# A change to a kernel

A Trainium2 kernel in raw Bass. Each change is traced through the code before it is run; then its result is given, and at the end why.

## The inputs

From the reference program:

~~~python
D_MODEL = 1024
BATCH = 1
SEQ = 256
DEPTH = 1
MEM_TOKENS = 256
EPS = 1e-6
MLA_HEADS = 8
MLA_NOPE = 64
MLA_ROPE = 32
MLA_V = 64
MLA_Q_RANK = 256
MLA_KV_RANK = 128
ROPE_BASE = 10000.0
Q_BLOCK = 128
HY_WIDTH = D_MODEL - MLA_HEADS * MLA_V
HY_ORDER = 2
HY_DIRS = 2
HY_BANDS = 16
HY_EMB = 1 + 2 * HY_BANDS
HY_FFN = 64
HY_TARGET = 1e-2
HY_FAST_PCT = 0.3
HY_SLOW_PCT = 1.5
OFF_Q = 0
OFF_KV = OFF_Q + MLA_Q_RANK
OFF_KR = OFF_KV + MLA_KV_RANK
OFF_HY = OFF_KR + MLA_ROPE
IN_COLS = OFF_HY + 3 * HY_WIDTH
MEM_HEADS = 4
MEM_HEAD_DIM = D_MODEL // MEM_HEADS
N_GROUPS = 4
EXPERTS_PER_GROUP = 8
TOP_K_IN_GROUP = 2
D_EXPERT = 256
D_MIX = D_MODEL
D_LRU = D_MIX // 2
D_ATTN = D_MIX - D_LRU
N_LRU_BLOCKS = 8
LRU_BLOCK = D_LRU // N_LRU_BLOCKS
CONV_WIDTH = 4
LRU_C = 8.0
N_HEADS = 8
HEAD_DIM = D_ATTN // N_HEADS
MOBA_BLOCK = 256
MOBA_TOPK = 3
Q_CHUNK = 32
REL_BUCKETS = 32
REL_MAX_DIST = 128
N_EXPERTS = N_GROUPS * EXPERTS_PER_GROUP
EXPERT_TOPK = 2
MOE_ROWS = 128
N_MOD = 6
def setup_inputs(seed=0):
    out = dict(first_inputs(seed))
    for name, value in second_inputs(seed + 1).items():
        if name != "x":
            out[name + "_2"] = value
    return out
def setup_inputs(seed=0):
    import zlib
    import numpy as np
    out = dict(_drawn_inputs(seed))
    spreads = {}
    factors = {'q_norm_g': 2.975,
     'hy_freq': 5.737,
     'attn_out_g': 3.166,
     'hy_out_g': 2.954,
     'cross_norm_g': 8.0,
     'mem_norm_g': 5.685,
     'ffn_norm_g': 3.702,
     'b_route_group': 7.656,
     'b_route_expert': 4.25,
     'final_norm_g': 20.798,
     'b_ada_2': 3.617,
     'conv_b_2': 8.0,
     'w_gate_a_2': 3.259,
     'b_gate_a_2': 64.0,
     'b_gate_x_2': 23.312,
     'rel_bias_2': 2.814,
     'norm_lru_g_2': 94.589,
     'norm_attn_g_2': 79.118,
     'ln1_b_2': 2.69,
     'b_router_group_2': 38.42,
     'b_router_expert_2': 60.756,
     'ln2_b_2': 2.76}
    for name, (base, spread) in spreads.items():
        noise = np.random.default_rng([zlib.crc32(name.encode()), seed]).standard_normal(out[name].shape)
        drawn = base * np.exp(spread * noise) if base else spread * noise
        out[name] = __import__('jax').numpy.asarray(drawn.astype(out[name].dtype))
    for name, factor in factors.items():
        out[name] = (out[name] * factor).astype(out[name].dtype)
    return out
~~~

## The kernel

This version passes the check below. Parts that the changes do not touch are left out, as marked.

~~~python
import itertools
from contextlib import ExitStack
import concourse.bass as bass
import numpy as np
from concourse import mybir
F32 = mybir.dt.float32
F32R = mybir.dt.float32r
I32 = mybir.dt.int32
ALU = mybir.AluOpType
ACT = mybir.ActivationFunctionType
AXX = mybir.AxisListType.X
P = 128
S = 256
D = 1024
KD = D // P
TT = S // P
# ... lines 17 to 20 left out
ORDER = 2
# ... lines 22 to 24 left out
NE = G * EPG
FE = 256
NPAIR = 2 * S
WIN = {1: 32, 2: 64}
PAD = 64
SORTED = NPAIR + PAD
NX = {b: NPAIR // w for b, w in WIN.items()}
XSTART, XEXPERT, XCOUNT, XRANK = NE, NE + 16, NE + 32, NE + 40
RING = 4
SLOT = 3 * KD * FE
# ... lines 35 to 50 left out
COL_AT, _n = {}, 0
# ... lines 52 to 57 left out
TAB_AT, _n = {}, 0
# ... lines 59 to 125 left out
UNITS = [("filt", 2048 + 2048 + 512 + 64 + 256 + 64 + 64), ("lat", KD * LAT), ("hy0", KD * HW), ("hy1", KD * HW), ("hy2", KD * HW),
         ("ada0", 4096), ("mla", 2 * H1 * P + H1 * NOPE + H1 * VD)] \
    + [(f"ada{i}", 4096) for i in range(1, 7)] \
    + [(n, 4096) for n in ("mk0", "mk1", "mv0", "mv1", "wo0", "wo1", "ada7", "mq0", "mq1", "mo0", "mo1", "ada8",
                           "ada9")]
# ... lines 131 to 137 stand in the diff
FEAT = S + 2 * FFN
STAGES = [("f1", 1, (1,)), ("hT", 4, (6, 7, 2, 4)), ("lat", 2, (3, 0)), ("f2", 1, (5,)), ("f3_0", 4, (1, 6, 7, 2)),
          ("f3_1", 4, (4, 3, 0, 5)), ("hy0", 2, (1, 6)), ("sp0", 5, (7, 2, 4, 3, 0)), ("sp1", 5, (2, 5, 3, 0, 7)),
          ("hy1", 2, (4, 5)), ("hyT0", 2, (1, 6)), ("latT", 2, (7, 0)), ("ada0", 1, (1,)), ("hy2", 2), ("hyT1", 2),
          ("uq", 4), ("uk", 4), ("uv", 2), ("hyT2", 2)]
STAGES += [("sc0", 1), ("sc1", 1), ("zs0", 4)]
for _h in range(H1):
    STAGES += [(f"pT{_h}", 1)] + ([(f"sc{_h + 2}", 1)] if _h + 2 < H1 else []) + ([("adac6", 1)] if _h == 5 else []) + [(f"pv{_h}", 1)]
    if _h == 2:
        STAGES += [("cv0", 2)]
    if _h == 5:
        STAGES += [("zs1", 4)]
STAGES += [("memT", 4), ("cv1", 2), ("mk", 4), ("mv", 4), ("mixT", 4), ("wo", 4), ("ada7", 1), ("cT", 4), ("adac7", 1), ("mq", 4),
# ... lines 151 to 164 stand in the diff
           ("ga", 2, (5, 6)), ("gx", 2, (7, 0)), ("ak", 2, (1, 2)), ("g1r", 2, (3, 4))]
STAGES += [("yl", 2, (6, 7)), ("av", 2, (4, 5)), ("as0", 1, (0,)), ("as1", 1, (1,))]
for _h in range(H1):
    STAGES += [(f"aT{_h}", 1, (2,))] + ([(f"as{_h + 2}", 1, (_h % 2,))] if _h + 2 < H1 else [])
    STAGES += {0: [("lss", 1, (5,))], 1: [("wpa0", 2, (6, 7))], 4: [("wpa1", 2, (6, 7))],
               6: [("wpb0", 1, (1,)), ("wpb1", 2, (4, 5))], 7: [("asa", 1, (0,))]}.get(_h, [])
    STAGES += [(f"ap{_h // 2}", 1, ((3, 4, 5, 3)[_h // 2],))] if _h % 2 == 0 else []
STAGES += [("wpc0", 1, (2,)), ("ass", 1, (0,))]
STAGES += _moe_stages(2)
PLACE_AT, _n, _used = {}, 0, [0] * 8
BESIDE_ADA = (2, 3, 4, 5, 6, 7, 0)
_cycle = BESIDE_ADA
for _name, _w, *_at in STAGES:
    if _name == "zs1":
        _cycle, _n = tuple(range(8)), _b + 1
    for _j in range(_w):
        _b = _at[0][_j] if _at else _cycle[(_n + _j) % len(_cycle)]
        PLACE_AT[_name, _j] = (_b, _used[_b])
        _used[_b] += 1
    _n += 0 if _at else _w
# ... lines 185 to 193 stand in the diff
SPLIT = ["lat", "hy0", "hy1", "hy2", "mk0", "mk1", "mv0", "mv1", "wo0", "wo1", "mq0", "mq1", "mo0", "mo1",
         "win0", "win2", "win3", "win1", "win4", "wp0", "wp1"]
CHUNKS = KD // 2
PARTS = [(_s, _c) for _s in SPLIT[:-3] for _c in range(CHUNKS)] \
    + [(_s, _c) for _s, _c0 in (("win4", 0), ("wp0", 0), ("win4", 2), ("wp1", 0), ("wp0", 2), ("wp1", 2)) for _c in (_c0, _c0 + 1)]
# ... lines 199 to 204 left out
def upto(order, tag, t=None):
    n = 0
    for name, w in order:
        if name == tag:
            return n + (w if t is None else t + 1)
        n += w
    raise KeyError(tag)
def two_blocks(nc, A, out):
    ctx = ExitStack()
    with ctx:
# ... lines 215 to 217 left out
        def sem(name):
            if name not in made:
                made[name] = ctx.enter_context(nc.semaphore(name))
            return made[name]
        tab = sb("tab", [P, NTAB])
        col = sb("col", [P, NCOL])
        X = sb("X", [P, TT, D])
        ROW = sb("ROW", [P, TT * D])
# ... lines 226 to 233 left out
        with ExitStack() as again:
            def twice(name, shape):
                return again.enter_context(nc.sbuf_tensor(name, shape, F32))
            ring = twice("ring", [P, RING, SLOT])
            HTf = twice("HT", [P, KD * S])
            XNf = twice("XN", [P, TT * D])
            arena = twice("arena", [P, AR])
        rounded = {t.name: sb(t.name + "_r", shape, F32R)
                   for t, shape in ((ring, [P, RING, SLOT]), (HTf, [P, KD * S]), (XNf, [P, TT * D]), (arena, [P, AR]))}
# ... lines 243 to 246 left out
        HT = three(HTf[:, :], KD)
        XN = three(XNf[:, :], TT)
        def T(name, rows=P):
# ... lines 250 to 258 left out
        def area(at, n):
            assert at + n <= AR
            return arena[:, at:at + n]
# ... lines 262 to 276 left out
        skip_z = three(area(12288, 1024), TT)
        prod = three(area(13312, 1024), TT)
        still = area(12288, 384)
# ... lines 280 to 295 left out
        at = 2 * KD * SORTED
# ... lines 297 to 316 left out
        xn_high = three(area(KD * SORTED + NPAIR, 2048), TT)
        xn_low = three(area(KD * SORTED + NPAIR + 2048, 2048), TT)
        diag2, g2half = three(HTf[:, 0:1024], KD), HTf[:, 1024:1536]
        oneh, relb, brow = area(at + 5632, 512), area(at + 5504, H1), area(at + 6144, 512)
        turned = area(0, S)
        route_at = at + 6656
# ... lines 323 to 335 left out
        def place(stage, j):
            return PLACE_AT[stage, j]
        taken = [0] * 8
        def take(pe, stage, j=0):
            b, use = place(stage, j)
            assert use == taken[b], (stage, j, taken)
            taken[b] += 1
            if use:
                pe.wait_ge(sem(f"bank_free{b}"), use)
            return bank[b]
        def full(last, stage, j=0):
            last.then_inc(sem(f"bank_full{place(stage, j)[0]}"), 1)
        def got(eng, stage, j=0):
            b, use = place(stage, j)
            eng.wait_ge(sem(f"bank_full{b}"), use + 1)
            return bank[b]
        def free(last, stage, j=0):
            last.then_inc(sem(f"bank_free{place(stage, j)[0]}"), 1)
        def ready(eng, stage, j=0):
            b, use = place(stage, j)
            eng.wait_ge(sem(f"bank_free{b}"), use + 1)
        def expert_banks(b):
            return [bank[i] for i in EXPERT[b]]
        def slot(i):
            return i % RING
        def arrived(eng, name):
            i = PLACE[name]
            eng.wait_ge(sem(f"slot_full{slot(i)}"), 16 * (i // RING + 1))
            return ring[:, slot(i), :]
        def vacated(sp, i):
            prev = i - RING
            if prev < 0:
# ... lines 368 to 374 stand in the diff
                sp.wait_ge(sem("ada_done"), ADA_DONE[name])
                return
            stage, j = LAST[name]
            b, use = place(stage, j)
            sp.wait_ge(sem(f"bank_full{b}"), use + 1)
# ... lines 380 to 384 left out
        def part_at(name, c):
            cols = (dict(UNITS + UNITS2)[name]) // KD
            u = ring[:, slot(PLACE[name]), :]
# ... lines 388 to 403 left out
        def low(dve, name, chunks):
            for c in chunks:
                dve.wait_ge(sem("w_high"), chunks_to(name, c))
# ... lines 407 to 413 stand in the diff
        ssq_o, rstd_o = stat(4), stat(4)
        ssq_c, rstd_c = stat(4), stat(2)
# ... lines 416 to 426 left out
        sum_z, half_z, mean_z, ssq_z = [{at: bn_[at[0]][at[1]][:, q:q + 1] for at in MEANS} for q in (9, 8, 10, 11)]
# ... lines 428 to 444 left out
        pos_both = route(4)
        pos1, pos2 = pos_both[:, 0:2], pos_both[:, 2:4]
# ... lines 447 to 453 stand in the diff
        @block.sync
        def _(sp):
            def load(i, src, width):
                vacated(sp, i)
                sp.dma_start(ring[:, slot(i), 0:width], src).then_inc(sem(f"slot_full{slot(i)}"), 16)
# ... lines 459 to 489 stand in the diff
                        sp.dma_start(ring[:, s, 0:GU], src[:, 0:GU]).then_inc(sem(f"slot_full{s}"), 16)
                        sp.wait_ge(sem(f"down_done{b + 1}"), e0 + (r - RING + 1))
                        sp.dma_start(ring[:, s, GU:SLOT], src[:, GU:SLOT]).then_inc(sem(f"slot_down{q}"), 16)
                s = slot(base + b)
                sp.wait_ge(sem("routed"), b + 1)
                if b == 1:
                    e = sp.value_load(tabi[0:1, XEXPERT:XEXPERT + 1], min_val=0, max_val=NE - 1)
                    src = w[bass.ds(e, 1)].rearrange("a p f -> p (a f)")
                    sp.wait_ge(sem("gu_done2"), NE - RING + 1)
                    sp.dma_start(ring[:, slot(base), 0:GU], src[:, 0:GU]).then_inc(sem(f"slot_full{slot(base)}"), 16)
# ... lines 500 to 506 stand in the diff
                        sp.wait_ge(sem(f"extra_down{b + 1}"), j + 1)
                        sp.dma_start(ring[:, s, :], w[bass.ds(e, 1)].rearrange("a p f -> p (a f)")
                                     ).then_inc(sem(f"extra_w{b + 1}"), 16)
                return n
            at = dict(UNITS)["filt"] - FEAT
            for t in range(TT):
                sp.dma_start(X[:, t, :], A["x"][t * P:(t + 1) * P, :]).then_inc(sem(f"x_in{t}"), 16)
            sp.dma_start(tab[:, 0:P], A["tab"][:, 0:P]).then_inc(sem("tab"), 16)
            sp.dma_start(col[:, :], A["col"]).then_inc(sem("tab"), 16)
            sp.dma_start(ring[:, slot(0), at:at + FEAT], A["filt"][:, at:at + FEAT]).then_inc(sem("feat"), 16)
            load(PLACE["lat"], A["lat"], dict(UNITS)["lat"])
            sp.wait_ge(sem("tab"), 32)
            sp.dma_start(tab[:, P:NTAB], A["tab"][:, P:NTAB]).then_inc(sem("tab"), 16)
            sp.dma_start(ring[:, slot(0), 0:at], A["filt"][:, 0:at]).then_inc(sem(f"slot_full{slot(0)}"), 16)
            sp.dma_start(dft, A["dft"]).then_inc(sem("dft"), 16)
            early = ("hy0", "hy1", "ada0", "mla", "hy2")
            for name, width in [(n, dict(UNITS)[n]) for n in early] + UNITS[2 + len(early):]:
                load(PLACE[name], A[name], width)
                if name == "hy0":
                    sp.dma_start(ROW[:, 1024:2048], bass.AP(A["hy_skip"].tensor, 0, [[0, P], [1, ORDER * HW]])
                                 ).then_inc(sem("skip"), 16)
            n = experts(0)
            for i, (name, width) in enumerate(UNITS2):
                if slot(MOE_AT[0] + RUNG[0] + i) == slot(MOE_AT[0]) and i < RING:
                    sp.wait_ge(sem("extra_down1"), n + 1)
                load(MOE_AT[0] + RUNG[0] + i, A[name], width)
            experts(1)
            for t in range(TT):
                for u in range(2):
                    sp.wait_ge(sem("x_end"), 2 * t + u + 1)
                    sp.dma_start(out[t * P:(t + 1) * P, u * 512:(u + 1) * 512], X[:, t, u * 512:(u + 1) * 512]
# ... lines 538 to 540 left out
        def _(pe):
            mm, tr = nc.tensor.matmul, nc.tensor.transpose
            def occupy(stage, j, n, w=ident, x=T("iota")[:, 0:256]):
                b, use = place(stage, j)
                if use:
                    pe.wait_ge(sem(f"bank_free{b}"), use)
                for _ in range(n):
                    mm(bank[b][:, 0:256], w, x, start=True, stop=True)
# ... lines 549 to 610 left out
            pe.wait_ge(sem("still"), 1)
# ... lines 612 to 663 left out
            def ada(i):
                first, end = ADA_SETS[i]
# ... lines 666 to 677 left out
            def ada_col(i):
                first, end = ADA_SETS[i]
                n = end - first
                ready(pe, f"ada{first}")
                ps = take(pe, f"adac{i}")
                rows = stack.rearrange("p (h i) -> p h i", h=2)[:, :, 0:n] if n > 1 else ones[:, 0:1]
                w = 2 * n if n > 1 else 1
                for c in range(4):
                    last = mm(ps[:, w * c:w * c + w], ada_sum(i)[:, c * P:(c + 1) * P], rows, start=True, stop=True)
                full(last, f"adac{i}")
# ... lines 688 to 781 left out
            for j in range(4):
# ... lines 783 to 789 left out
                full(last, "mixT", j)
            token_out("wo", ["wo0", "wo1"], HT, low_m, banks_of("mixT"))
            ada(7)
            occupy("cT", 0, 3)
            transposed("cT", XN, KD, "xn_c")
            ada_col(7)
            channel_out("mq", ["mq0", "mq1"], HT, low_m, banks_of("cT"))
            occupy("xs0", 0, 2)
# ... lines 798 to 808 left out
            occupy("xT0", 0, 3)
# ... lines 810 to 821 left out
            ada(8)
            occupy("mo", 0, 2)
            token_out("mo", ["mo0", "mo1"], oT, low_m, [(f"xv{h}", 0) for h in range(XH)])
            ada(9)
# ... lines 826 to 834 left out
                return last
            def moe(b):
# ... lines 837 to 844 stand in the diff
                    ready(pe, f"rT{b}", k // 2)
                    g = 64 * (k % 2)
# ... lines 847 to 849 left out
                full(last, f"rt{b}")
                ps = take(pe, f"rl{b}")
                ready(pe, f"rt{b}")
# ... lines 853 to 855 left out
                full(last, f"rl{b}")
                if b == 1:
                    ada_col(9)
                acc = {}
                def start_sum(js):
                    for j in js:
                        acc[j] = take(pe, f"sct{b}", j)
                        mm(acc[j][:, :], ident if b == 1 else alpha, X[:, j // 2, (j % 2) * 512:(j % 2 + 1) * 512],
                           start=True, stop=False)
                if b == 2:
                    pe.wait_ge(sem("diag2"), 1)
                    start_sum((0, 1))
                    occupy("cnt2", 0, 2)
# ... lines 869 to 875 stand in the diff
                mm(ps[:, NE:2 * NE], T("tri"), M12[:, 1, :], start=True, stop=False)
# ... lines 877 to 885 stand in the diff
                                  start=t + i == 0, stop=t + i == TT)
                    if t:
                        full(last, f"gx{b}", k)
                gx = [take(pe, f"gx{b}", k) for k in range(3)]
# ... lines 890 to 894 left out
                for k in range(3, KD):
                    gx.append(take(pe, f"gx{b}", k))
# ... lines 897 to 906 left out
                for k in range(KD):
                    ready(pe, f"gx{b}", k)
# ... lines 909 to 911 left out
                def halves(w):
                    return w[:, 0:GU // 2], w[:, GU // 2:GU]
# ... lines 914 to 930 left out
                def down(w, hb=hb, d_bank=d_bank):
                    for f in range(2):
                        for half in range(2):
                            o = f * D + half * 512
# ... lines 935 to 938 left out
                def last_to_tokens():
# ... lines 940 to 943 left out
                    for t in range(TT):
                        for h in range(2):
                            rows = slice(64 * h, 64 * h + 64)
                            mm(acc[2 * t + h][:, :], R(onto[b][rows, i, t * P:(t + 1) * P]), R(y_last[rows, :]),
                               start=False, stop=False)
                    pe.wait_ge(sem(f"y_low{b}"), NE - 1 + b)
                    for t in range(TT):
                        for h in range(2):
                            rows = slice(64 * h, 64 * h + 64)
                            full(mm(acc[2 * t + h][:, :], R(onto[b][rows, i, t * P:(t + 1) * P]), R(y_last_low[rows, :]),
                                    start=False, stop=True), f"sct{b}", 2 * t + h)
                def to_tokens(i):
                    for u in (y_high, y_low):
                        for t in range(TT):
                            for h in range(2):
                                rows = slice(64 * h, 64 * h + 64)
                                last = mm(acc[2 * t + h][:, :], R(onto[b][rows, i, t * P:(t + 1) * P]), R(u[rows, :]),
                                          start=False, stop=False)
# ... lines 962 to 983 stand in the diff
                    if 1 not in first:
                        if isinstance(e, int) and e == 1:
                            ready(pe, f"slots{b}")
                        pe.wait_ge(sem(f"gu_sb{b}"), e)
                        gu_T().then_inc(sem(f"guT_done{b}"), 1)
# ... lines 989 to 997 stand in the diff
                    if not first_window:
                        pe.wait_ge(sem(f"xwin{b}"), e)
                    gate_up(xsT[:, :, 0:wide] if first_window else xwin[:, r % 2], gate_arrived(e, r)).then_inc(sem(f"gu_done{b}"), 1)
                    if 0 not in first:
                        pe.wait_ge(sem(f"y_low{b}"), e - 1)
                        to_tokens(r % 2).then_inc(sem(f"to_tokens{b}"), 1)
                    if isinstance(e, int) and e == last_step:
# ... lines 1005 to 1007 left out
                    if 1 not in first:
                        pe.wait_ge(sem(f"hb{b}"), e)
                        if b == 1 and isinstance(e, int) and e == 1:
                            ready(pe, "bias")
                        down(down_arrived(e - 1, (r - 1) % RING)).then_inc(sem(f"down_done{b}"), 1)
# ... lines 1013 to 1025 left out
                down(down_arrived(last_step, last_step % RING), hb_x[b], list_bank).then_inc(sem(f"down_done{b}"), 1)
                pe.wait_ge(sem(f"y_low{b}"), last_step)
                to_tokens(b - 1).then_inc(sem(f"to_tokens{b}"), 1)
                with pe.If(n > 0):
                    with pe.Fori(0, n) as j:
                        w = ring[:, slot(base + b - 1), :]
# ... lines 1032 to 1042 left out
                        down(w[:, GU:SLOT], hb_x[b]).then_inc(sem(f"extra_down{b}"), 1)
# ... lines 1044 to 1047 left out
            occupy("xl", 0, 4)
# ... lines 1049 to 1168 left out
        def _(act):
# ... lines 1170 to 1246 left out
            def ada_evac(i):
                stage = f"ada{ADA_SETS[i][0]}"
                ps = got(act, stage)
                free(A_(ada_sum(i), ps[:, :], ACT.Copy), stage)
# ... lines 1251 to 1348 left out
            def half_squares(stage, u, t, sums):
                ready(act, stage, 2 * u + t)
                cols = slice(u * 512, (u + 1) * 512)
                square(XN[:, t, cols], X[:, t, cols], sums[:, 2 * u + t:2 * u + t + 1])
            def deviations(stage, sums, eps, dev, n):
                for t in range(TT):
# ... lines 1355 to 1357 left out
                    A_(dev[:, t:t + 1], sums[:, 2 + t:3 + t], ACT.Sqrt, scale=1.0 / D, bias=eps[:, t:t + 1]
# ... lines 1359 to 1368 left out
            ada_evac(7)
# ... lines 1370 to 1398 left out
            got(act, f"xv{XH - 3}")
            free(A_(probT[:, (XH - 1) % 2, :, :], three(ps[:, :], TT), ACT.Copy), f"xT{XH - 1}")
# ... lines 1401 to 1407 stand in the diff
                half_squares("mo", 0, t, ssq_r)
            high(act, "mo1", (3,))
            link(A_(idle, eps_2, ACT.Sqrt))
            deviations("mo", ssq_r, eps_r, dev_r, 2)
            ada_evac(9)
            link(A_(idle, eps_2, ACT.Exp))
            def moe(b):
# ... lines 1415 to 1420 left out
                channel_evac(f"rT{b}", HT, 4, gain, shift)
                A_(R(xn_high[:, 0, :]), XN[:, 0, :], ACT.Copy).then_inc(sem("xn_high"), 1)
                ps = got(act, f"rt{b}")
                free(A_(turned, ps[:, 0:S], ACT.Copy), f"rt{b}")
# ... lines 1425 to 1433 left out
                if b == 2:
                    for j in range(2):
# ... lines 1436 to 1442 stand in the diff
                    else:
                        last = A_(xsT[:, k, 0:NPAIR], ps[:, :], ACT.Identity, scale=gain(k), bias=shift(k))
                    free(last, f"gx{b}", k)
# ... lines 1446 to 1460 left out
                def evac_gu(e, first=False):
                    act.wait_ge(sem(f"gu_done{b}"), e + 1)
                    if not first:
                        act.wait_ge(sem(f"guT_done{b}"), e)
                    A_(gu_sb[:, 0:gu_cols], gu_bank[:, 0:gu_cols], ACT.Copy).then_inc(sem(f"gu_sb{b}"), 1)
                def weigh(e, i):
                    if b == 1:
                        act.wait_ge(sem("cur1"), e + 1)
                        act.wait_ge(sem("down_done1"), e + 1)
# ... lines 1470 to 1498 left out
                if b == 1:
                    weigh(NE - 2, 0)
                    act.wait_ge(sem("cur1"), NE)
                    act.wait_ge(sem("down_done1"), NE)
# ... lines 1503 to 1530 left out
            A_(dev_u[:, 0:1], ssq_z[0, 0], ACT.Sqrt, scale=1.0 / D, bias=eps_f[:, 0:1]).then_inc(sem("dev"), 1)
# ... lines 1532 to 1632 left out
            def statistics(i, t):
                act.wait_ge(sem("mean"), MEANS.index((i, t)) + 1)
                link(A_(junk2, X[:, t, :], ACT.Square, bias=mean_z[i, t], accum_out=ssq_z[i, t]))
                A_(dev_n[i][:, t:t + 1], ssq_z[i, t], ACT.Sqrt, scale=1.0 / D, bias=eps_2).then_inc(sem("dev"), 1)
# ... lines 1637 to 1648 left out
            A_(mean_z[3, 1], z[:, 1:2], ACT.Identity, scale=-1.0 / D, bias=z[:, 2:3]).then_inc(sem("mean"), 1)
# ... lines 1650 to 1656 left out
            A_(dev_n[3][:, 1:2], z[:, 4:5], ACT.Sqrt, scale=1.0 / D, bias=z[:, 5:6]).then_inc(sem("dev"), 1)
        @block.vector
        def _(dve):
            V = nc.vector
            V.memset(still, 0.0).then_inc(sem("still"), 1)
# ... lines 1662 to 1754 left out
            def modulation(i):
                ps = got(dve, f"adac{i}")
                first, end = ADA_SETS[i]
                n = end - first
                to, bias = [v.rearrange("p (i c) -> p c i", c=4) for v in (mod[:, 4 * first:4 * end], C("b_ada_2", 4 * first, 4 * n))]
                if n == 1:
                    free(V.tensor_tensor(to, three(ps[:, 0:4], 4), bias, ALU.add), f"adac{i}")
                    return
                parts = ps[:, 0:8 * n].rearrange("p (c h i) -> p c h i", c=4, h=2)
                link(V.tensor_tensor(to, parts[:, :, 0, :], bias, ALU.add))
                free(V.tensor_tensor(to, to, parts[:, :, 1, :], ALU.add), f"adac{i}")
# ... lines 1766 to 1876 left out
            def gated(n):
                dve.wait_ge(sem("skip_z"), TT * (n + 1))
# ... lines 1879 to 1933 left out
            def residual(stage, units, tag, sums, eps, beside=lambda: None):
                low(dve, units[0], (2, 3))
                low(dve, units[1], (0, 1))
                for j in range(4):
                    if j == 2:
                        low(dve, units[1], (2, 3))
                        dve.wait_ge(sem("squares"), upto(SQUARES, tag, 1))
                        V.tensor_scalar(eps, sums[:, 0:2], 1.0 / D, EPS1, ALU.mult, ALU.add).then_inc(sem("eps"), 1)
# ... lines 1942 to 1946 left out
            def scaled(tag, dev, rstd, done):
                for t in range(TT):
                    dve.wait_ge(sem("dev"), DEVS.index((tag, t)) + 1)
                    link(V.reciprocal(rstd[:, t:t + 1], dev[:, t:t + 1]))
                    V.tensor_scalar(XN[:, t, :], X[:, t, :], rstd[:, t:t + 1], None, ALU.mult).then_inc(sem("normed"), 1)
# ... lines 1952 to 2004 left out
            def window(e, i, table=0):
                return dve.value_load(tabi[0:1, bass.ds(table + e, 1)] if not isinstance(e, int)
                                      else tabi[0:1, table + e:table + e + 1], min_val=0, max_val=NPAIR)
            def moe(b):
# ... lines 2009 to 2013 left out
                channel_evac(f"rT{b}", HT, 4, gain, shift)
# ... lines 2015 to 2019 left out
                ps = got(dve, f"rl{b}")
# ... lines 2021 to 2023 left out
                free(V.tensor_tensor(L, lg, biasr[b - 1].unsqueeze(1).broadcast_to([P, TT, G + NE]), ALU.add), f"rl{b}")
                ready(dve, f"rl{b}")
# ... lines 2026 to 2041 left out
                V.tensor_tensor(m2, i2, m1, ALU.subtract).then_inc(sem("logits"), 1)
                V.tensor_tensor(cand4, lgg, gmx.unsqueeze(2).broadcast_to([P, TT, G]), ALU.subtract
# ... lines 2044 to 2050 stand in the diff
                link(V.tensor_tensor_scan(incl, counts, zero32, 0.0, ALU.add, ALU.add))
                link(V.tensor_tensor(starts, incl, counts, ALU.subtract))
                free(V.tensor_tensor(posm, three(ps[:, 0:2 * NE], TT), starts.unsqueeze(1).broadcast_to([P, TT, NE]),
# ... lines 2054 to 2078 left out
                def sorted_out(k):
                    ps = got(dve, f"gx{b}", k)
                    if shift is None:
                        last = V.tensor_scalar(xsT[:, k, 0:NPAIR], ps[:, :], gain(k), None, ALU.mult)
                    else:
                        last = V.tensor_scalar(xsT[:, k, 0:NPAIR], ps[:, :], gain(k), shift(k), ALU.mult, ALU.add)
                    free(last, f"gx{b}", k)
# ... lines 2086 to 2088 left out
                if b == 1:
                    ready(dve, "adac9")
                    link(V.tensor_scalar(mod[:, 8:16], mod[:, 8:16], 1.0, None, ALU.add))
                    V.tensor_scalar(mod[:, 32:40], mod[:, 32:40], 1.0, None, ALU.add).then_inc(sem("mod"), 1)
                wide, gu_sum, sg, hb, xwin = expert_tiles(b)
# ... lines 2094 to 2100 stand in the diff
                    ready(dve, f"gx{b}", k)
                V.tensor_copy(xwin[:, 1], xsT[:, :, bass.ds(second, wide)]).then_inc(sem(f"xwin{b}"), 1)
                free(slots_out(listed, got(dve, f"slots{b}")), f"slots{b}")
                ready(dve, f"slots{b}")
                if b == 2:
                    for j in range(2):
                        ready(dve, "g2r", j)
# ... lines 2108 to 2111 left out
                def to_slots(e, i, first=False, lists=listed, column=None):
                    if not first:
                        dve.wait_ge(sem(f"to_tokens{b}"), e - 1)
                    V.tensor_copy(cur[:, i, :], lists[:, bass.ds(e if column is None else column, 1), :].rearrange("p e c -> p (e c)")
# ... lines 2116 to 2118 left out
                def gated(i, bank=None):
                    return V.scalar_tensor_tensor(out=y_gated, in0=(d_bank if bank is None else bank)[:, :], scalar=cur[:, i, 1:2], in1=g2half,
# ... lines 2121 to 2140 left out
                def hidden(e, first=False, to=hb):
# ... lines 2142 to 2145 left out
                    if not first and to is hb:
                        dve.wait_ge(sem(f"down_done{b}"), e)
# ... lines 2148 to 2294 left out
            def block2_start(t, mean, sub):
                dve.wait_ge(sem("dev"), DEVS.index((0, t)) + 1)
                link(V.reciprocal(rstd_n[0][:, t:t + 1], dev_u[:, t:t + 1]))
                V.tensor_scalar(XN[:, t, :], X[:, t, :], mean, rstd_n[0][:, t:t + 1], sub, ALU.mult).then_inc(sem("normed"), 1)
            dve.wait_ge(sem("rows"), 16)
# ... lines 2300 to 2302 left out
            V.tensor_scalar(mean_z[0, 0], sum_z[0, 0], half_z[0, 0], -1.0 / D, ALU.add, ALU.mult).then_inc(sem("mean"), 1)
# ... lines 2304 to 2406 left out
            def wp_attention(t):
# ... lines 2408 to 2414 left out
                V.tensor_scalar(mean_z[1, t], sum_z[1, t], half_z[1, t], -1.0 / D, ALU.add, ALU.mult).then_inc(sem("mean"), 1)
# ... lines 2416 to 2481 left out
            def mid_norm(t):
                dve.wait_ge(sem("rows"), 48)
# ... lines 2484 to 2491 left out
                V.tensor_scalar(mean_z[2, t], sum_z[2, t], -1.0 / D, None, ALU.mult).then_inc(sem("mean"), 1)
# ... lines 2493 to 2502 left out
            dve.wait_ge(sem("rows"), 80)
# ... lines 2504 to 2515 left out
            for u in range(2):
                ps = got(dve, "sct2", u)
# ... lines 2518 to 2525 left out
        def _(pool):
# ... lines 2527 to 2543 left out
            def broadcast_row(dst, name, n, done):
                a = A[name]
                pool.dma_start(dst, bass.AP(a.tensor, 0, [[0, P], [1, n]])).then_inc(sem(done), 16)
# ... lines 2547 to 2550 left out
            for n, m in enumerate((krb[:, :, :], cm[:, :, :], zero32)):
# ... lines 2552 to 2554 left out
            for b, name in enumerate(("rbias", "rbias_2")):
                broadcast_row(biasr[b], name, G + NE, "bias_r")
            root(["x"], ssq_x, rstd_x, D, EPS1, "x")
# ... lines 2558 to 2562 left out
            for n in range(ORDER):
                pool.wait_ge(sem("z_folds"), 2 * n + 2)
                for t in range(TT):
                    G_.tensor_tensor(skip_z[:, t, :], Z[:, t, :], skip[:, n, :], ALU.mult).then_inc(sem("skip_z"), 1)
                    pool.wait_ge(sem("skip_z"), TT * n + t + 1)
# ... lines 2568 to 2581 stand in the diff
                got(pool, "gx", j)
            broadcast_row(ROW[:, 0:1024], "ln1_g_2", D, "rows")
            broadcast_row(ROW[:, 1024:2048], "ln1_b_2", D, "rows")
# ... lines 2585 to 2587 left out
            broadcast_row(ROW[:, 0:1024], "ln2_g_2", D, "rows")
            broadcast_row(ROW[:, 1024:2048], "ln2_b_2", D, "rows")
# ... lines 2590 to 2592 left out
def _padded(w, rows=P):
    out = np.zeros((rows,) + w.shape[1:], w.dtype)
    out[:w.shape[0]] = w
    return out
def _experts(gate, up, down):
    n = gate.shape[0]
    out = np.empty((n, P, SLOT), gate.dtype)
# ... lines 2600 to 2602 left out
    out[:, :, KD * 512:] = down.reshape(n, FE // P, P, D).transpose(0, 2, 1, 3).reshape(n, P, -1)
    return out
def _arrays(i):
    t, dft, filt, feat, onehot = _tables()
    g = {k: np.asarray(v) for k, v in i.items()}
    a = {"x": g["x"][0], "mem": g["mem"][0], "tab": t, "dft": dft, "onehot": onehot,
         "hy_skip": g["hy_skip"][0], "final_norm_g": g["final_norm_g"], "rel_bias_2": g["rel_bias_2"],
# ... lines 2610 to 2630 left out
    for name, key in (("mk", None), ("mv", None), ("wo", "w_out"), ("mq", "w_mq"), ("mo", "w_mo"), ("wp", "w_out_2")):
# ... lines 2632 to 2663 left out
~~~

## The check

Each version is built for the chip and then run in the instruction-level simulator with its race detector on. The run must end, and the outputs must be finite and agree with the reference within bounds. A version can fail by a data race, a semaphore race, a deadlock, NaN or inf, wrong values, a read of memory that it has not written, or a refusal by the build. The simulator fills memory that was never written with NaN and refuses most reads of bytes that still belong to an earlier tile.

## Change 1, to the kernel above

~~~diff
--- before.py
+++ after.py
@@ -131,7 +131,7 @@
 UNITS1 = len(UNITS)
 UNITS2 = [(n, 4096) for n in ("win0", "ada10", "ada11", "win2", "win3", "win1", "win4", "wp0", "wp1")]
 PLACE = {n: i for i, (n, _) in enumerate(UNITS)}
-RUNG = [NE - 1, NE]
+RUNG = [NE - 2, NE]
 MOE_AT = [UNITS1, UNITS1 + RUNG[0] + len(UNITS2)]
 PLACE.update({n: UNITS1 + RUNG[0] + i for i, (n, _) in enumerate(UNITS2)})
 GU = 2 * KD * FE
@@ -151,14 +151,14 @@
            ("xs0", 1), ("xs1", 1)]
 for _h in range(XH):
     STAGES += [(f"xT{_h}", 1)] + ([(f"xs{_h + 2}", 1)] if _h + 2 < XH else []) + [(f"xv{_h}", 1)]
-STAGES += [("ada8", 1), ("mo", 4), ("ada9", 1)]
+STAGES += [("ada8", 1), ("mo", 4)]
 EXPERT = {1: (6, 7, 5, 0), 2: (4, 5, 6, 7)}
 def _moe_stages(b):
     one = b == 1
-    return [(f"rT{b}", 4, *(() if one else ((7, 4, 5, 6),)))] + [("adac8", 1)] * one + [(f"rt{b}", 1, *(() if one else ((4,),))), (f"rl{b}", 1, ((3,), (5,))[b - 1])] + [("adac9", 1)] * one \
-        + ([("cnt1", 1)] if one else [("sct2", 4, (0, 1, 2, 3)), ("cnt2", 1, (6,)), ("g2r", 2, (7, 4))]) \
-        + [(f"gx{b}", 8, ((3, 4, 5, 6, 7, 0, 1, 2), (4, 5, 6, 7, 4, 5, 6, 7))[b - 1])] \
-        + ([("bias", 1, (5,)), ("slots1", 1, (0,)), ("sct1", 4, (1, 2, 3, 4))] if one else [("slots2", 1, (5,))])
+    return [(f"rT{b}", 4, ((5, 6, 7, 0), (7, 4, 5, 6))[b - 1])] + [(f"rt{b}", 1, ((2,), (4,))[b - 1]), (f"rl{b}", 1, ((3,), (5,))[b - 1])] + [("adac9", 1, (0,))] * one \
+        + ([("cnt1", 1, (7,)), ("sct1", 4, (1, 2, 3, 4))] if one else [("sct2", 4, (0, 1, 2, 3)), ("cnt2", 1, (6,)), ("g2r", 2, (7, 4))]) \
+        + [(f"gx{b}", 8, ((5, 6, 7, 0, 5, 6, 7, 0), (4, 5, 6, 7, 4, 5, 6, 7))[b - 1])] \
+        + ([("bias", 1, (5,)), ("slots1", 1, (0,))] if one else [("slots2", 1, (5,))])
 STAGES += _moe_stages(1)
 STAGES += [("ada10", 1, (1,))]
 STAGES += [("uT", 4, (3, 4, 5, 6)), ("xl", 2, (7, 0)), ("adac11", 1, (2,)), ("aq", 2, (3, 4)),
@@ -185,9 +185,10 @@
 LAST = {"filt": ("sp1", 2), "lat": ("lat", 1), "hy0": ("hy0", 1), "hy1": ("hy1", 1), "hy2": ("hy2", 1), "mla": ("uv", 1)}
 for _s, _st in (("mk", "mk"), ("mv", "mv"), ("wo", "wo"), ("mq", "mq"), ("mo", "mo")):
     LAST.update({f"{_s}0": (_st, 1), f"{_s}1": (_st, 3)})
-LAST.update({f"ada{_i}": (f"adac{_i}", 0) for _i in (6, 7, 8, 9, 11)})
-ADA_SETS = {_i: _s for _s in ((0, 7), (7, 8), (8, 9), (9, 10), (10, 12)) for _i in range(*_s)}
-ADA_DONE = {f"ada{_i}": _n + 1 for _n, _i in enumerate((0, 1, 2, 3, 4, 5, 10))}
+LAST.update({f"ada{_i}": (f"adac{_i}", 0) for _i in (6, 7, 11)})
+LAST["ada9"] = ("ada8", 0)
+ADA_SETS = {_i: _s for _s in ((0, 7), (7, 8), (8, 10), (10, 12)) for _i in range(*_s)}
+ADA_DONE = {f"ada{_i}": _n + 1 for _n, _i in enumerate((0, 1, 2, 3, 4, 5, 8, 10))}
 LAST.update({f"win{_i}": (_st, 1) for _i, _st in enumerate(("xl", "yl", "aq", "ak", "av"))})
 LAST.update({"wp0": ("wpb1", 0), "wp1": ("wpb1", 1)})
 MIX = {(0, 0): ("wpb0", 0), (0, 1): ("wpc0", 0), (1, 0): ("wpb1", 0), (1, 1): ("wpb1", 1)}
@@ -368,7 +369,7 @@
                 return
             for b, m in enumerate(MOE_AT):
                 if m <= prev < m + RUNG[b]:
-                    sp.wait_ge(sem(f"down_done{b + 1}"), prev - m + 1 + (RUNG[b] < NE and prev - m >= RING))
+                    sp.wait_ge(sem(f"down_done{b + 1}"), prev - m + 1 + (NE - RUNG[b]) * (prev - m >= RING))
                     return
             name = next(n for n, q in PLACE.items() if q == prev)
             if name in ADA_DONE:
@@ -407,7 +408,7 @@
                 w, h = part_at(name, c)
                 nc.vector.tensor_tensor(R(w), w, R(h), ALU.subtract).then_inc(sem("w_low"), 1)
         def ada_sum(i):
-            return ring[:, slot(PLACE[f"ada{i}"]), 4096:4608]
+            return area(at + 3584, 512) if i == 9 else ring[:, slot(PLACE[f"ada{i}"]), 4096:4608]
         ssq_x, rstd_x = stat(2), stat(2)
         ssq_l, rstd_l = stat(4), stat(4)
         ssq_m, rstd_m = stat(2), stat(2)
@@ -447,7 +448,8 @@
         mk8, tm8, mk8b = [{1: three(x1, NX[1]), 2: three(XNf[:, 512 * q:512 * q + NX[2] * NE], NX[2])}
                           for q, x1 in enumerate((area(KD * SORTED, 512), area(at + 3584, 512), area(at + 4096, 512)))]
         xst, xid, xrk = [{1: area(at + 5632 + q, 16), 2: XNf[:, 1536 + q:1552 + q]} for q in (0, 16, 32)]
-        fifth_gu, fifth_down = (XNf[:, :], HTf[:, :]), area(KD * SORTED + NPAIR, SLOT - GU)
+        outside = (((XNf[:, :], HTf[:, :]), ROW[:, :]),
+                   ((area(KD * SORTED + NPAIR, 2048), area(KD * SORTED + NPAIR + 2048, 2048)), X[:, :, :].rearrange("p t d -> p (t d)")))
         prod4, rank4 = route(128).rearrange("p (k t e) -> p k t e", k=2, t=TT), route(4)
         block = ctx.enter_context(nc.Block())
         W_MOE = [A["experts"], A["experts_2"]]
@@ -459,31 +461,43 @@
             def experts(b):
                 base = MOE_AT[b]
                 w = W_MOE[b]
-                for e in range(RING):
+                if b == 0:
+                    sp.wait_ge(sem("skip_z"), TT * ORDER)
+                    for j in range(2):
+                        k, use = place("mixT", j)
+                        sp.wait_ge(sem(f"bank_full{k}"), use + 1)
+                    sp.dma_start(outside[0][1], w[RING, :, GU:SLOT]).then_inc(sem("outside0"), 16)
+                for e in ((2, 0, 1, 3), range(RING))[b]:
                     load(base + e, w[e, :, 0:GU], GU)
                     sp.dma_start(ring[:, slot(base + e), GU:SLOT], w[e, :, GU:SLOT]
                                  ).then_inc(sem(f"slot_down{e}"), 16)
                 first = RING
                 if b == 0:
                     first = 3 * RING
+                    def beside_ring(n):
+                        for q in range(2):
+                            sp.dma_start(outside[n][0][q], w[RING + n, :, q * GU // 2:(q + 1) * GU // 2]
+                                         ).then_inc(sem(f"outside{n}"), 16)
                     sp.wait_ge(sem("xn_low"), TT)
                     k, use = place("rt1", 0)
                     sp.wait_ge(sem(f"bank_full{k}"), use + 1)
-                    for q in range(2):
-                        sp.dma_start(fifth_gu[q], w[RING, :, q * GU // 2:(q + 1) * GU // 2]).then_inc(sem("fifth_gu"), 16)
+                    beside_ring(0)
+                    k, use = place("gx1", 0)
+                    sp.wait_ge(sem(f"bank_full{k}"), use + 1)
+                    sp.dma_start(outside[1][1], w[RING + 1, :, GU:SLOT]).then_inc(sem("outside1"), 16)
                     k, use = place("gx1", KD - 1)
                     sp.wait_ge(sem(f"bank_full{k}"), use + 1)
-                    sp.dma_start(fifth_down, w[RING, :, GU:SLOT]).then_inc(sem("fifth_down"), 16)
-                    for e in range(RING + 1, first):
-                        q = (e - 1) % RING
-                        last_user = e - RING - (e <= 2 * RING)
+                    beside_ring(1)
+                    for e in range(RING + 2, first):
+                        q = (e - 2) % RING
+                        last_user = e - RING - 2 * (e < 2 * RING + 2)
                         sp.wait_ge(sem("gu_done1"), last_user + 1)
                         sp.dma_start(ring[:, slot(base + q), 0:GU], w[e, :, 0:GU]).then_inc(sem(f"slot_full{slot(base + q)}"), 16)
                         sp.wait_ge(sem("down_done1"), last_user + 1)
                         sp.dma_start(ring[:, slot(base + q), GU:SLOT], w[e, :, GU:SLOT]).then_inc(sem(f"slot_down{q}"), 16)
                 with sp.Fori(first, NE - RING + 1, RING) as e0:
                     for r in range(RING):
-                        q = (r - 1) % RING if b == 0 else r
+                        q = (r - 2) % RING if b == 0 else r
                         s = slot(base + q)
                         src = w[bass.ds(e0 + r, 1)].rearrange("a p f -> p (a f)")
                         sp.wait_ge(sem(f"gu_done{b + 1}"), e0 + (r - RING + 1))
@@ -500,7 +514,7 @@
                     sp.wait_ge(sem("down_done2"), NE - RING + 1)
                     sp.dma_start(ring[:, slot(base), GU:SLOT], src[:, GU:SLOT]).then_inc(sem("slot_down0"), 16)
                 n = sp.value_load(tabi[0:1, XCOUNT:XCOUNT + 1], min_val=0, max_val=NX[b + 1] - 1)
-                sp.wait_ge(sem(f"down_done{b + 1}"), NE - RING + 2)
+                sp.wait_ge(sem(f"down_done{b + 1}"), NE - RING + 3 - b)
                 with sp.If(n > 0):
                     with sp.Fori(0, n) as j:
                         e = sp.value_load(tabi[0:1, bass.ds(XEXPERT + b + j, 1)], min_val=0, max_val=NE - 1)
@@ -837,8 +851,6 @@
                 if b == 2:
                     occupy("rT2", 0, 18)
                 transposed(f"rT{b}", XN, KD, f"xn_r{b}")
-                if b == 1:
-                    ada_col(8)
                 pe.wait_ge(sem("wr"), 16 * b)
                 ps = take(pe, f"rt{b}")
                 for k in range(KD):
@@ -869,7 +881,8 @@
                     pe.wait_ge(sem("diag2"), 2)
                     gate_row("g2r", diag2)
                 else:
-                    occupy("cnt1", 0, 8)
+                    start_sum((0, 1))
+                    occupy("cnt1", 0, 5)
                 pe.wait_ge(sem("hot"), b)
                 ps = take(pe, f"cnt{b}")
                 mm(ps[:, 0:NE], T("tri"), M12[:, 0, :], start=True, stop=True)
@@ -877,9 +890,8 @@
                 mm(ps[:, NE:2 * NE], ones, M12[:, 0, :], start=False, stop=True)
                 mm(ps[:, 2 * NE:3 * NE], ones, M12[:, 0, :], start=True, stop=False)
                 full(mm(ps[:, 2 * NE:3 * NE], ones, M12[:, 1, :], start=False, stop=True), f"cnt{b}")
-                if b == 2:
-                    start_sum((2, 3))
-                occupy(f"gx{b}", 0, 6 if b == 1 else 1)
+                start_sum((2, 3))
+                occupy(f"gx{b}", 0, 3 if b == 1 else 1)
                 def gather(k, t):
                     for i, x in enumerate((xn_high, xn_low)):
                         last = mm(gx[k][:, :], R(x[:, t, k * P:(k + 1) * P]), R(sel[:, t, :]),
@@ -962,22 +974,25 @@
                     return last
                 base = MOE_AT[b - 1]
                 def rung(e, r):
-                    return (r - 1) % RING if b == 1 and not (isinstance(e, int) and e < RING) else r
+                    return (r - 2) % RING if b == 1 and not (isinstance(e, int) and e < RING) else r
+                def beside_ring(e):
+                    return e - RING if b == 1 and isinstance(e, int) and RING <= e < RING + 2 else None
                 def gate_arrived(e, r):
-                    if b == 1 and isinstance(e, int) and e == RING:
-                        pe.wait_ge(sem("fifth_gu"), 32)
-                        return fifth_gu
+                    n = beside_ring(e)
+                    if n is not None:
+                        pe.wait_ge(sem(f"outside{n}"), 48)
+                        return outside[n][0]
                     q = rung(e, r)
-                    i = base + r - (b == 1 and not (isinstance(e, int) and e < RING))
+                    i = base + r - 2 * (b == 1 and not (isinstance(e, int) and e < RING))
                     pe.wait_ge(sem(f"slot_full{slot(base + q)}"), (e - r) * (16 // RING) + 16 * (i // RING + 1))
                     return halves(ring[:, slot(base + q), :])
                 def down_arrived(e, r):
-                    if b == 1 and isinstance(e, int) and e == RING:
-                        pe.wait_ge(sem("fifth_down"), 16)
-                        return fifth_down
+                    n = beside_ring(e)
+                    if n is not None:
+                        return outside[n][1]
                     q = rung(e, r)
                     ahead = 16 * (NE // RING - (q == RING - 1)) if b == 2 else 0
-                    more = 0 if b == 1 and r == 0 and not (isinstance(e, int) and e < RING) else 16
+                    more = 0 if b == 1 and r < 2 and not (isinstance(e, int) and e < RING) else 16
                     pe.wait_ge(sem(f"slot_down{q}"), (e - r) * (16 // RING) + more + ahead)
                     return ring[:, slot(base + q), GU:SLOT]
                 def step(e, r, first=()):
@@ -989,9 +1004,7 @@
                         if isinstance(e, int) and e == NE:
                             pe.wait_ge(sem("extra_x2"), 1)
                             slot_lists(b, list_bank).then_inc(sem("list2"), 1)
-                        if b == 1 and isinstance(e, int) and e < 3:
-                            start_sum((2, 3) if e == 1 else (0, 1))
-                        elif b == 1:
+                        if b == 1:
                             for _ in range(1 if isinstance(e, int) and e < unrolled else 3):
                                 mm(list_bank[:, 0:256], ident, T("iota")[:, 0:256], start=True, stop=True)
                     first_window = isinstance(e, int) and e == 0
@@ -1401,7 +1414,6 @@
             high(act, "mo0", (0, 1))
             x_out(XH - 2)
             x_out(XH - 1)
-            ada_evac(8)
             high(act, "mo0", (2, 3))
             high(act, "mo1", (0, 1, 2))
             for t in range(TT):
@@ -1436,7 +1448,7 @@
                         ps = got(act, "g2r", j)
                         rows = slice(64 * j, 64 * j + 64)
                         free(A_(g2half[rows, :], ps[rows, :], ACT.Copy), "g2r", j)
-                for k in range(0, KD, 2):
+                for k in (0, 1, 2, 3, 4, 6) if b == 1 else range(0, KD, 2):
                     ps = got(act, f"gx{b}", k)
                     if shift is None:
                         last = A_(xsT[:, k, 0:NPAIR], ps[:, :], ACT.Copy, scale=gain(k))
@@ -2044,7 +2056,6 @@
                                 ).then_inc(sem("logits"), 1)
                 split_low(1)
                 if b == 1:
-                    modulation(8)
                     modulation(9)
                 ps = got(dve, f"cnt{b}")
                 link(V.tensor_copy(counts, ps[:, 2 * NE:3 * NE]))
@@ -2094,7 +2105,7 @@
                 V.memset(xsT[:, :, NPAIR:SORTED], 0.0).then_inc(sem("pad"), 1)
                 dve.wait_ge(sem("pad"), 2 * b - 1)
                 second = window(1, 1)
-                for k in range(1 if b == 1 else 3, KD, 2):
+                for k in range(5 if b == 1 else 3, KD, 2):
                     sorted_out(k)
                 dve.wait_ge(sem("pad"), 2 * b)
                 for k in range(0, KD):
@@ -2568,14 +2579,13 @@
             root(["m"], ssq_m, rstd_m, D, EPS1, "m")
             root(["ao"], ssq_o[:, 0:2], rstd_o[:, 0:2], HW, EPS1, "ao")
             root(["z"], ssq_o[:, 2:4], rstd_o[:, 2:4], HW, EPS1, "z")
-            for j in range(2):
-                ready(pool, "mixT", j)
-            broadcast_row(ROW[:, 0:1024], "final_norm_g", D, "rows")
             got(pool, "rt1")
             pool.dma_start(oneh, A["onehot"]).then_inc(sem("onehot"), 16)
             pool.dma_start(relb[0:BUCKETS, :], A["rel_bias_2"]).then_inc(sem("onehot"), 16)
             G_.memset(relb[BUCKETS:BUCKETS + 1, :], NEG).then_inc(sem("mask_row"), 1)
             pool.wait_ge(sem("mask_row"), 1)
+            pool.wait_ge(sem("down_done1"), RING + 1)
+            broadcast_row(ROW[:, 0:1024], "final_norm_g", D, "rows")
             pool.wait_ge(sem("f_gain"), 2 * TT)
             pool.dma_start(ROW[:, 0:1024], A["gates_w"]).then_inc(sem("gates_w"), 16)
             for j in range(2):
~~~

### Trace

1. Hunks in order.
 - `RUNG = [NE - 2, NE]`: shifts `MOE_AT[1]` and the `UNITS2` places.
 - STAGES: drops `ada9`/`adac8`, pins the block-1 MoE banks and moves `sct1` before `gx1`.
 - LAST/ADA tables: ada8 and ada9 become one set.
 - `vacated`: new offset for block 1.
 - `ada_sum(9)`: moves from a ring slot to arena 12800..13312 (`at` = 9216).
 - `outside`: two experts beside the ring, in XN/HT/ROW and in arena/X.
 - SP `experts`: new load order, semaphores `outside0/1`, ring index `(r - 2) % RING`.
 - PE: `ada_col(8)` gone, `start_sum` moved, new `rung`, `gate_arrived`, `down_arrived`, fill matmuls in every step.
 - ACT: `ada_evac(8)` gone, `gx` split changed. DVE: `modulation(8)` gone, `sorted_out` from 5.
 - Pool: `final_norm_g` row loaded after `down_done1 >= RING + 1`.

2. Places. UNITS has 7+6+13 = 26 entries, so `UNITS1` = 26 and block 1's base slot is 2. UNITS2 sits at 56..64, and `MOE_AT[1]` = 26+30+9 = 65, slot 1. `vacated(56)`: prev 52, prev-m = 26, wait `down_done1 >= 26+1+2 = 29`, which is expert 28. Slot 0 is q = 2, whose last user is expert 28. Agrees.

3. Banks. Per bank, PE order against STAGES: bank 5 `rT1_0, gx0, gx4, bias`; bank 6 `rT1_1, gx1, gx5`; bank 7 `rT1_2, cnt1, gx2, gx6`; bank 0 `rT1_3, adac9, gx3, gx7, slots1`; banks 1, 2, 3, 4 end in `sct1`, with `rt1` before it on 2 and `rl1` on 3. PE takes rT, rt, rl, adac9, sct 0/1, cnt, sct 2/3, gx: the same order. The open `sct1` groups on 1..4 are untouched by gx (5,6,7,0) and by EXPERT[1] (6,7,5,0). ACT takes k 0,1,2,3,4,6 and DVE 5,7, so each gx bank is freed once.

4. The ada pair. Does one set of two units hold together? Stage `ada8` spans ada(8) and ada(9); `ada_evac(9)` frees it; `ada_col(9)` waits `ready(pe, "ada8")`. n = 2, w = 4, 16 columns; `modulation(9)` writes `mod[:, 32:40]`, which `ready(dve, "adac9")` precedes before the +1. `vacated(28)` (prev 24, ada8) waits `ada_done >= 7`; the increment inside `ada` is left out. `ada_sum(9)` shares bytes with block 1's `tm8`; `modulation(9)` stands before `got(dve, cnt1)`, so the PE read ends before later DVE table work. What else uses arena 12800..13312 during cross attention is left out.

5. Outside expert 4: its down goes into ROW after `skip_z >= 4` (pool's last read of `skip`) and `bank_full` of mixT 0 and 1. The old code waited for `bank_free` there; PE's transposes are complete at `bank_full`, as TensorE matmuls complete in program order by the Trainium skill's TensorE page. The ROW readers in left-out lines are unseen. Three DMAs give 48, and `gate_arrived` waits 48. The pool's overwrite of ROW waits `down_done1 >= 5`, which is expert 4's down.

6. Outside expert 5: down into X after `bank_full` of gx1 0. PE's X reads (`start_sum` 0..3) stand before gather 0, so they are done. DVE and ACT reads of X precede the normed tiles that PE transposed. gate/up into xn_high and xn_low wait for `gx1` 7 full, after the last gather. 48 again. Ordered.

7. Block 1 ring reloads. e = 6..11: q = 0,1,2,3,0,1; last_user = 0,1,2,3,6,7. Correct. Loop e0 = 12..28: e = 12 (r = 0) goes to q = 2, waits `gu_done1 >= 9`, expert 8. Correct; e = 31 (r = 3) goes to q = 1 after expert 27. Correct.

8. `slot_full` in block 1. e = 6: i = 26, 16 + 112 = 128; slot 2 had 6 units, then experts 0 and 6: 8 loads = 128. e = 8: i = 24, 32 + 112 = 144; slot 0 had 7 units, then experts 2 and 8: 144. e = 9: 144, the same on slot 1. Block 2, e = 0: i = 65, 16*17 = 272; slot 1 loads 1,5,..,65 = 17. Agrees.

9. `slot_down` in block 1: e = 6: (4)*4 + 16 = 32, second load of q0. e = 8 (r = 0): 32 + 0 = 32, second of q2. e = 10: 48, third of q0. `more` was changed to `r < 2` and fits.

10. `slot_down` carried into block 2. The line `ahead = 16 * (NE // RING - (q == RING - 1)) if b == 2 else 0` is unchanged. Block 1's loads per q: q0: 0,6,10,...,30 = 8. q1: 1,7,11,...,31 = 8. q2: 2,8,12,16,20,24,28 = 7. q3: 3,9,...,29 = 7. `ahead` gives 8,8,8,7. For the old code, with one expert outside, q2 was 2,7,11,...,31 = 8 and q3 7, so the constant matched then. Now q2 is one load too high.

11. Following it: block 2, expert 2: r = 2, q = 2, (e-r)*4 = 0, more = 16, ahead = 128, so PE waits `slot_down2 >= 144`. Block 1 leaves 7*16 = 112; `experts(1)` loads expert 2: 128. The next increment of `slot_down2` is in the Fori at e0 = 4, r = 2, behind `sp.wait_ge(sem("down_done2"), 4 + (2 - 4 + 1))` = 3. `down_done2` reaches 3 only when PE issues expert 2's down, which stands behind the 144. Does anything else increment `slot_down2`? UNITS2 go through `load`, which increments only `slot_full`; the extras use `extra_w`; the end of block 2 increments `slot_down0`. Nothing in print.

12. Remaining: the fill matmul into `list_bank` at e = 1 follows `ready(pe, slots1)` in the same branch, and gx banks are all ready before step 0. The pool's later wait does not hold up `onehot`, which is issued before it.

13. Weighing. The cycle of step 11 is independent of schedule: PE waits for 144 on a semaphore that stops at 128, and SP waits for the down PE is holding back. The arena reuse of step 4 and the ROW reuse of step 5 could only add a race in unseen lines; the printed lines show none. The forecast is a hang at block 2's third expert.

Verdict before the run: it deadlocks (chance of passing: 4 in 100).

### Result

The version deadlocked.

~~~text
DeadlockException: Deadlock detected!
simulate(): machine quiescent with 24 timeline(s) still parked — deadlock:
  Core 0: PE waits for SP, SP waits for PE.
  The program has branches, so an instruction said to be still to come may never run.
  Core 0: PE is stuck at I-4053 (Matmult, kernel.py:948): slot_down2 (Sem120) is 128 and must be >= 144. SP I-353 (DMACopy, kernel.py:506) would add 16, but comes 1 instruction after I-8069, where SP is stuck.
  Core 0: SP is stuck at I-8069 (FusedRegOps, just before kernel.py:506): down_done2 (Sem133) is 2 and must be >= 3. PE I-4056 (Matmult, kernel.py:948) would add 1, but comes 3 instructions after I-4053, where PE is stuck; 6 more instruct
~~~

## Trying a fix

Steps 10 and 11 found it. PE's 144 on `slot_down2` is `ahead` = 128 plus `more` = 16; SP can reach only 128, then waits for `down_done2 >= 3`. A second outside expert leaves q = 2, like q = 3, seven block-1 loads. `ahead` must subtract one for both.

~~~diff
--- before.py
+++ after.py
@@ -992,5 +992,5 @@
                         return outside[n][1]
                     q = rung(e, r)
-                    ahead = 16 * (NE // RING - (q == RING - 1)) if b == 2 else 0
+                    ahead = 16 * (NE // RING - (q >= RING - 2)) if b == 2 else 0
                     more = 0 if b == 1 and r < 2 and not (isinstance(e, int) and e < RING) else 16
                     pe.wait_ge(sem(f"slot_down{q}"), (e - r) * (16 // RING) + more + ahead)
~~~

Block 2's expert 2 now waits for 112 + 16 = 128, exactly what has been loaded, and each later use of q = 2 adds 16 on both sides. Queues 0, 1 and 3 keep 128, 128 and 112, and expert NE still waits for 272 on `slot_down0`. Block 1's counts are untouched. The remaining risk is a wrong value or a race in the later part of block 2 that the deadlock hid; the printed counts there agree. Chance of passing: 90 in 100.

The patched version passed the check.

The pass confirms that PE's wait on rung 2 is now met, and that no later fault hidden by the deadlock shows in the simulator; the patched version was not run on a chip. The patch cures the fault and gives up nothing: both outside experts stay and no order is added. The printed code shows no other offset to mend. The change's other hunks passed together, and none is proven alone.

## Why change 1 failed

Every wait must be reachable by increments that do not stand behind it; the rule comes from the code and the message. In the kernel before the change only expert 4 was outside, so rung 2 took experts 2, 7, 11, ..., 31, which is 8 loads, and the line's constant matched.

On a chip (not run) the same wait could never be met; the Trainium skill's page on debugging hangs lists unsatisfiable semaphore waits as a cause.

The trace in hindsight. Steps 10 and 11 decided it, and both hold.

Step 1 is false where it says "fill matmuls in every step": they stand under `if 1 not in first:` and `if b == 1:`, so only in such block 1 steps.

Steps 4 and 5 left arena and `ROW` reuse open on left-out lines. The patched version keeps both and passed with the race detector on, which settles those doubts for the simulator only. The trace named no definite second fault.

To carry over. When a change moves loads off a ring, recount each rung's increments over the whole first block and compare them with every offset that a later block adds to its waits on the same semaphores.
